# A change to a kernel

A Trainium2 kernel in raw Bass. Each change is traced through the code before it is run; then its result is given, and at the end why.

## The inputs

From the reference program:

~~~python
D_MODEL = 1024
BATCH = 1
SEQ = 256
DEPTH = 2
CHUNK = 64
Q_BLOCK = 128
RMS_EPS = 1e-6
FOX_HEADS = 4
FOX_HEAD_DIM = 64
DSA_HEADS = 4
DSA_HEAD_DIM = 64
DSA_KV_RANK = 128
IDX_HEADS = 8
IDX_HEAD_DIM = 32
IDX_TOPK = 256
RWKV_HEADS = 8
RWKV_HEAD_DIM = 64
RWKV_W_LORA = 64
RWKV_A_LORA = 64
RWKV_V_LORA = 32
RWKV_G_LORA = 128
RWKV_LN_EPS = 64e-5
FOX_W = FOX_HEADS * FOX_HEAD_DIM
DSA_W = DSA_HEADS * DSA_HEAD_DIM
RWKV_W = RWKV_HEADS * RWKV_HEAD_DIM
N_BRANCH = 3
GATE_W = N_BRANCH * D_MODEL
D_FF_DENSE = 2816
N_EXPERTS = 8
TOP_K_EXPERTS = 2
D_FF_EXPERT = 3584
FOX_COLS = (FOX_W, FOX_W, FOX_W, FOX_HEADS)
DSA_COLS = (DSA_W, DSA_KV_RANK, IDX_HEADS * IDX_HEAD_DIM, IDX_HEAD_DIM, IDX_HEADS)
RWKV_COLS = (RWKV_W, RWKV_W, RWKV_W, RWKV_W_LORA, RWKV_A_LORA, RWKV_G_LORA)
FOX_IN = sum(FOX_COLS)
DSA_IN = sum(DSA_COLS)
RWKV_IN = sum(RWKV_COLS)
D_IN = FOX_IN + DSA_IN + RWKV_IN + GATE_W
kernel_name = "hybrid_fox_dsa_rwkv7_moe_trunk"
~~~

The reference program's inputs, by name, type and shape:

~~~text
x: float32 [1, 256, 1024]
w_in: float32 [2, 1024, 6316]
b_gate: float32 [2, 3072]
g_mix: float32 [2, 1024]
fox_f_bias: float32 [2, 4]
dsa_kv_norm: float32 [2, 128]
dsa_w_uk: float32 [2, 4, 64, 128]
dsa_w_uv: float32 [2, 4, 128, 64]
rwkv_mu: float32 [2, 1792]
rwkv_w0: float32 [2, 512]
rwkv_w_up: float32 [2, 64, 512]
rwkv_a0: float32 [2, 512]
rwkv_a_up: float32 [2, 64, 512]
rwkv_g_up: float32 [2, 128, 512]
rwkv_k_k: float32 [2, 512]
rwkv_k_a: float32 [2, 512]
rwkv_r_k: float32 [2, 8, 64]
rwkv_ln_g: float32 [2, 512]
rwkv_ln_b: float32 [2, 512]
vres_down: float32 [1, 1024, 32]
vres_mu: float32 [1, 32]
vres_up: float32 [1, 32, 512]
vres_v0: float32 [1, 512]
p_fox: float32 [2, 256, 1024]
p_dsa: float32 [2, 256, 1024]
p_rwkv: float32 [2, 512, 1024]
w_out: float32 [2, 1024, 1024]
g_ffn: float32 [2, 1024]
ffn_w_gate: float32 [1, 1024, 2816]
ffn_w_up: float32 [1, 1024, 2816]
ffn_w_down: float32 [1, 2816, 1024]
router_w: float32 [1, 1024, 8]
router_b: float32 [1, 8]
moe_w_gate: float32 [1, 8, 1024, 3584]
moe_w_up: float32 [1, 8, 1024, 3584]
moe_w_down: float32 [1, 8, 3584, 1024]
g_final: float32 [1024]
~~~

## The kernel

This version passes the check below. Parts that the changes do not touch are left out, as marked.

~~~python
from contextlib import ExitStack
import concourse.bass as bass
from concourse import mybir
F32 = mybir.dt.float32
I32 = mybir.dt.int32
ALU = mybir.AluOpType
ACT = mybir.ActivationFunctionType
AX = mybir.AxisListType.X
PE_ENGINE = mybir.EngineType.PE
P = 128
D = 1024
KD = D // P
# ... lines 13 to 31 left out
NE = 8
FFE = 3584
NIT = 10
NPOS = 2 * NIT
LN_EPS = 64e-5
DECAY = 0.6065306597126334
# ... lines 38 to 42 left out
GROUPS = (NG, SCAP // 32)
NSLOT = sum(GROUPS)
NMAIN = NE // 2
HALVES = ((0, 512), (2048, 384))
NLOAD = 24
# ... lines 48 to 50 left out
FIN = (2, 5, 7, 0, 1, 4, 3, 6)
NSMALL = 17
def trunk(nc, a, out):
    ctx = ExitStack()
    with ctx:
# ... lines 56 to 93 left out
        tab = place("tab", [1, NPOS + 2], dt=I32)
# ... lines 95 to 98 left out
        cst = place("cst", [P, 8])
        junk = place("junk", [P, 1])
        tokr = place("tokr", [P, NT])
        fsq = place("fsq", [P, NT, 4])
        frs = place("frs", [P, NT])
# ... lines 104 to 125 left out
        grow = place("grow", [P, D], h0)
# ... lines 127 to 129 left out
        NS, NSE = 3, 8
# ... lines 131 to 206 left out
        xt = place("xt", [P, NT, D], r1)
# ... lines 208 to 210 left out
        ht = place("ht", [P, NT, D], mask0)
        xg = place("xg", [P, NG, KD, 32], lora0 + 4 * 2 * NG * 512)
        Ys = place("Ys", [P, NG, 256], norm0)
        assert mask0 + 4 * NT * D <= mask1 and norm0 + 4 * NG * 256 <= lora0
        E = overlay(moe0 + 4 * KD * 384 + 2048, end, [("SpT", [P, NG, T]), ("Sl", [P, NT, CAP]), ("Sp", [P, NT, NG, 4, 32]),
                                ("lg", [P, NT, NE]), ("mr", [P, NT, NE]), ("sl", [P, NT, NE]),
                                ("eqr", [P, NT, NE]), ("nr", [P, 4]),
                                ("gt", [P, NT, NE]), ("ex", [P, NT, NE]), ("pos", [P, NT, NE]),
                                ("tot", [P, NE]), ("ekey", [P, NE]), ("rank", [P, NE]),
                                ("small", [P, NE]), ("place2", [P, NE]), ("over", [P, NE]), ("extra", [P, NE]),
                                ("cb", [P, NE]), ("first", [P, NE]), ("capx", [P, NE]), ("count", [1, 2]),
                                ("eid", [P, NPOS]), ("base", [P, NPOS]),
                                ("posI", [P, NT, NPOS]), ("gateI", [P, NT, NPOS])])
        (SpT, Sl, Sp, lg, mr, sl, eqr, nr, gt, ex, pos) = (E[n] for n in (
            "SpT", "Sl", "Sp", "lg", "mr", "sl", "eqr", "nr", "gt", "ex", "pos"))
        H = overlay(h0 + 4 * KD * 384, ring0, [("beats", [P, NE, NE]), ("oh", [P, NPOS, NE]), ("ohx", [P, NPOS, NE]),
                                      ("ohf", [P, NPOS, NE]), ("pr", [P, NT, NPOS, NE])])
        beats, oh, ohx, ohf, pr = (H[n] for n in ("beats", "oh", "ohx", "ohf", "pr"))
        (tot, ekey, rank, small, place2, over, extra, cb, first, capx, count) = (E[n] for n in (
            "tot", "ekey", "rank", "small", "place2", "over", "extra", "cb", "first", "capx", "count"))
# ... lines 231 to 233 left out
        aT = [place(f"aT{g}", [P, 16, 32], at) for g, at in enumerate(
            (h0 + 4 * KD * 384, h0 + 4 * KD * 384 + 2048, moe0 + 4 * KD * 384))]
        banks = [ctx.enter_context(nc.psum_tensor(f"bank{i}", [P, 512], F32)) for i in range(8)]
        def sem(name):
            return ctx.enter_context(nc.semaphore(name))
        S = {n: sem(n) for n in (
            "consts", "rows_in", "gmix_in", "gmix", "tok_std", "tok_inv", "diag", "x_in", "smallw_in", "vecs", "sq_ready", "std_ready", "h_ready",
            "x_ready", "squares", "added", "fox_z", "fox_e", "fox_l", "fox_F", "max_ready", "exp_ready", "p_ready",
            "css", "cstd", "cn_ready", "sel_ready", "shift_ready", "k_ready", "tanh_ready", "masks", "amasks", "w_zero",
            "cum_ready", "ksq", "kinv", "kk_ready", "rk_ready", "exps_ready", "ar_ready", "ginv",
            "v_ready", "lo_ready", "t_first", "ti_ready", "t_copied", "x_copied", "gn_ready", "gsq", "gstd", "o_ready", "merged",
# ... lines 245 to 251 stand in the diff
        spare_full = [sem(f"spare_full{i}") for i in range(2)]
        bank_full = [sem(f"bank_full{i}") for i in range(8)]
        bank_done = [sem(f"bank_done{i}") for i in range(8)]
        def need(eng, name, value):
            assert value > 0
            eng.wait_ge(S[name], value)
        def stepper(eng, name):
            n = [0]
            def step(ins):
                ins.then_inc(S[name], 1)
                n[0] += 1
            def sync():
                if n[0]:
                    eng.wait_ge(S[name], n[0])
# ... lines 266 to 270 left out
        def open_bank(pe, name, b=None):
# ... lines 272 to 278 left out
            return banks[b]
        def close_bank(ins, name):
            ins.then_inc(bank_full[filling[name][0]], 1)
        def take(eng, name):
            b, n = filling[name]
            eng.wait_ge(bank_full[b], n)
            return banks[b]
# ... lines 286 to 291 left out
        loads = [0] * NSE
# ... lines 293 to 304 left out
        def ring_at(n):
            return (n + NS) % NSE
        def early(i, n):
            if n in SPARE[i]:
                k = SPARE[i][n]
                return spare[k], spare_full[k], 16 * (sum(list(SPARE[m].values()).count(k) for m in range(i))
                                                      + sum(SPARE[i].get(m) == k for m in range(n + 1)))
            q = RUN.index(NLOAD * i + n)
            si = ring_at(q)
            return slots[si], slot_full[si], 16 * (loads[si] + q // NSE + 1)
        def later_at(n):
            return ring_at(len(RUN) + n)
        early_loads = [sum(ring_at(q) == si for q in range(len(RUN))) for si in range(NSE)]
        w_in = a["w_in"]
        def c3(t, k, n):
            return t[:, 0:k * n].rearrange("p (k n) -> p k n", k=k)
# ... lines 321 to 324 left out
        def quarters(w, m):
            kind, c = MATS[m]
            if kind == "down":
                x_ = min(2, (FF - 512 * c) // 256)
                t = c3(w, 2 * x_, D)
                return [t[:, x_ * j:x_ * j + x_, 512 * i:512 * i + 512] for i, j in ((0, 0), (0, 1), (1, 0), (1, 1))]
            mh = min(256, (FF - 512 * c) // 2)
            t = c3(w, KD, 2 * mh)
            return [t[:, 4 * j:4 * j + 4, mh * i:mh * i + mh] for i, j in ((0, 0), (0, 1), (1, 0), (1, 1))]
        def mixes(m):
            kind, c = MATS[m]
            n = 512 if kind == "down" else min(256, (FF - 512 * c) // 2)
# ... lines 337 to 340 left out
        MATS = [(w, c) for c in range(NCH) for w in ("gate", "up")]
# ... lines 342 to 348 left out
        def _(pe):
# ... lines 350 to 367 left out
            def norm(n):
                if n:
                    b = open_bank(pe, f"st{n}")
                    for i, (kh, tt) in enumerate(QUADS):
                        pe.wait_ge(S["squares"], 4 * n + i + 1)
                        for k in range(4 * kh, 4 * kh + 4):
                            ins = mm(b[:, tt:tt + 1], nsq2[:, k, tt * P:(tt + 1) * P], ones[:, 0:1],
                                     start=i == 0 and k == 4 * kh, stop=i == 3 and k == 4 * kh + 3,
                                     skip_group_check=True)
                    close_bank(ins, f"st{n}")
            def token_sums(b, src, ks, first, last):
                for k in ks:
                    for tt in range(NT):
                        ins = mm(b[:, tt:tt + 1], src[:, k, tt * P:(tt + 1) * P], ones[:, 0:1],
                                 start=first and k == ks[0] and tt == 0, stop=last and k == ks[-1],
                                 skip_group_check=True)
# ... lines 384 to 388 left out
            def first_pair(name, w, n):
                b = v2(open_bank(pe, name))
                ks = (4, 5, 6, 7, 0, 1, 2, 3) if n else range(KD)
                for i, k in enumerate(ks):
                    if i in (0, 4):
                        pe.wait_ge(S["xr_ready"], (11 + i // 4) if n else 2 + i // 2)
# ... lines 395 to 421 left out
            for l in range(DEPTH):
# ... lines 423 to 627 left out
                for tt in range(NT):
                    b = v4(open_bank(pe, f"{l}vt{tt}"))
                    for j in range(4):
                        src = (mx[:, 8 + j] if l else vf[:, j])[:, tt * P:(tt + 1) * P]
# ... lines 632 to 716 left out
                def filler():
                    nm, src, off, g, j = fill.pop(0)
# ... lines 719 to 749 left out
                for c in range(NC):
# ... lines 751 to 770 left out
                    if c < NC - 1:
# ... lines 772 to 778 left out
                        for j in range(4):
                            for u in range(2):
                                ins = mm(bz[hs(u), j * HD:(j + 1) * HD], bt[hs(q), tt, head(u, j)],
                                         SA[hs(q), tt, col(u, j)], start=False, stop=j == 3,
                                         skip_group_check=True)
# ... lines 784 to 898 left out
                if l == 0:
# ... lines 900 to 928 left out
                    def plain(n, between=None):
# ... lines 930 to 932 left out
                        if n == 0:
                            pe.wait_ge(S["xr_ready"], 6)
                        block_of(o[:, 0], a11, lambda k: t[:, k, 0:P])
                        if n == 0:
                            between()
                            pe.wait_ge(S["xr_ready"], 8)
                        close_bank(block_of(o[:, 1], a12, lambda k: t[:, 4 + k, 0:P]), f"dm{n}b0")
                    def mixed_first(n):
# ... lines 941 to 943 left out
                        pe.wait_ge(S["mix_ready"], 4 * n + 4)
                        pe.wait_ge(S["h_ready"], KD + 4)
                        block_of(o3[:, 1], s4, lambda k: h[:, 4 + k, P:T])
                        pe.wait_ge(S["hd_ready"], 2)
# ... lines 948 to 950 left out
                        pe.wait_ge(S["hd_ready"], 3)
                        close_bank(block_of(bank7(n, 1)[:, 0], s2, lambda k: hd[:, 0, k, :]), f"dm{n}b1")
                        pe.wait_ge(S["hd_ready"], 4)
                        close_bank(block_of(o3[:, 0], a22, lambda k: hd[:, 2, k, :]), f"dm{n}b3")
                    def mixed(n):
# ... lines 956 to 959 left out
                        pe.wait_ge(S["mix_ready"], 4 * n + 3)
# ... lines 961 to 965 left out
                        pe.wait_ge(S["mix_ready"], 4 * n + 4)
# ... lines 967 to 979 left out
                    for n in range(NGU, len(MATS)):
# ... lines 981 to 984 left out
                        final = n == len(MATS) - 1
                        pe.wait_ge(S["hid_mix"], 4 * (c + 1))
                        def product(i, w, rhs):
# ... lines 988 to 993 left out
                            for r in range(4):
                                for k in range(x_):
                                    ins = mm(v4(banks[i])[:, r, :], w[:, k, r * P:r * P + P], rhs[:, k, :],
                                             start=new and r == 0 and k == 0, stop=final and r == 3 and k == x_ - 1,
                                             skip_group_check=True)
# ... lines 999 to 1005 left out
                        pe.wait_ge(S["mix_ready"], 4 * n + 3)
# ... lines 1007 to 1012 left out
                        pe.wait_ge(S["mix_ready"], 4 * n + 4)
                        ins = product(6, s4, hall[:, hi, P:T])
                        if not final:
                            ins.then_inc(S["dense_used"], 1)
# ... lines 1017 to 1023 left out
            def hold_clock(n):
                for i in range(n):
                    mm(banks[filling["1xo3"][0]][:, 0:T], ident[:, :], x[:, i, :], start=True, stop=True)
# ... lines 1027 to 1030 left out
            mm(b[:, 0:2 * NE].rearrange("p (t e) -> p t e", t=NT), upto[:, :], sl[:, :, :],
               start=True, stop=False, skip_group_check=True)
            mm(b[:, NE:3 * NE].rearrange("p (t e) -> p t e", t=NT), ones[:, :],
               sl[:, 0:1, :].broadcast_to([P, NT, NE]), start=False, stop=False, skip_group_check=True)
            close_bank(mm(b[:, 2 * NE:3 * NE], ones[:, :], sl[:, 1, :], start=False, stop=True,
                          skip_group_check=True), "cn")
# ... lines 1037 to 1048 left out
            def gather(ng):
                for g in range(ng):
                    for tt in range(NT):
                        for p in range(4):
                            ins = mm(banks[g][32 * p:32 * p + 32, 0:256].rearrange("s (b c) -> s b c", c=32),
# ... lines 1054 to 1056 left out
            def scatter(ng):
                for j in range(2):
                    for g in range(ng):
                        for p in range(4):
                            ins = mm(v2(banks[SCAT[p]])[:, j, :], Ys[32 * p:32 * p + 32, g, j * P:(j + 1) * P],
                                     SpT[32 * p:32 * p + 32, g, :], start=g == 0, stop=g == ng - 1)
                            if j == 1 and g == ng - 1:
                                ins.then_inc(S["s_full"], 1)
            def token_rows(n):
                tt, p = n // 4, n % 4
                for k in range(2 * p, 2 * p + 2):
                    mm(banks[FIN[n]][:, (k % 2) * P:(k % 2) * P + P], x[:, k, tt * P:(tt + 1) * P], ident[:, :],
                       start=k % 2 == 0, stop=False, skip_group_check=True)
            def item(s, i, j, last=False, hint=False, first=False):
                ng, ahead, marked = GROUPS[s], GROUPS[1 - s], None
                half_at = (2 * NG * s, 2 * NG * s + ng)
                def slot(n):
                    if first:
                        room, full, count = early(2 * i + s, n)
                        pe.wait_ge(full, count)
                        return room
                    si, r = later_at(n), n // NSE
                    pe.wait_ge(slot_full[si], i * 96 + 16 * (loads[si] + early_loads[si] + 3 * s - 6 + r + 1))
                    return slots[si]
# ... lines 1081 to 1091 left out
                def project(full, n0, width, b0, free, between=None):
                    for q in range(4):
# ... lines 1094 to 1097 left out
                        w = c3(slot(n0 + q), 2, 4 * width)
                        for g in range(ng):
                            if q == 0 and free is not None:
                                free(g)
                            for kk in range(2):
                                k = 2 * q + kk
                                for p in range(4):
                                    o = banks[b0 + g][32 * p:32 * p + 32, 0:width]
                                    ins = mm(o.rearrange("s (q x) -> s q x", q=4), xg[:, g, k, :],
                                             rows_of(w[:, kk, :], p), start=k == 0, stop=k == KD - 1)
# ... lines 1108 to 1113 stand in the diff
                    for g in range(ng):
                        if q == 0:
                            pe.wait_ge(S["aT_done"], i * 10 + (half_at[half] + g + 1))
                            if half == 0 and g == 2 and j is not None:
                                added(4)
                        o = banks[7][:, 0:256] if g == 2 else banks[6][:, 256 * g:256 * g + 256]
                        for b in range(nb_):
                            for p in range(4):
                                ins = mm(o[32 * p:32 * p + 32, :], aT[g][:, nb_ * q + b, :],
                                         w[:, b, 256 * p:256 * p + 256],
                                         start=half == 0 and q == 0 and b == 0 and g != 1,
                                         stop=half == 1 and q == 3 and b == nb_ - 1, skip_group_check=True)
                        if half == 1 and q == 3 and g == 1 and ng > 2:
                            ins.then_inc(S["d_full"], 1)
                    ins.then_inc(S["slots_used"], 1)
                def selection_t(ng):
                    for g in range(ng):
                        o = banks[4][:, 0:256] if g == 2 else banks[3][:, 256 * g:256 * g + 256]
# ... lines 1132 to 1143 left out
                project("up_full", 4, 512, 3, None if j is None else up_bank)
                project("gate_full", 8, 384, 0, gate_bank_again)
                if last:
                    added(4)
                for q in range(4):
                    down(0, 12, q)
                    if last and q < 3:
# ... lines 1151 to 1157 stand in the diff
                    if last and q == 1:
                        token_rows(4)
                        token_rows(5)
                    if last and q == 2:
                        pe.wait_ge(S["spt_done"], i * 3 + 3)
                        token_rows(6)
                    if hint and q == 2:
                        marked = pe.mark_branch_hint_location()
                if not last:
# ... lines 1167 to 1174 left out
            pe.wait_ge(S["tab_ready"], 2)
            rounds = pe.value_load(tab[0:1, NPOS:NPOS + 1], min_val=1, max_val=NIT - 1)
# ... lines 1177 to 1179 left out
            with nc.body("item_loop", valid_engines=[PE_ENGINE]):
                j = nc.snap(item_reg, min_val=1, max_val=NIT - 1)
# ... lines 1182 to 1186 left out
            item(1, rounds, rounds, last=True)
            pe.wait_ge(S["ys_act"], rounds * 2 + 2)
            last = GROUPS[-1]
            for tt in range(NT):
                if tt:
                    token_rows(7)
                for g in range(last):
                    for p in range(4):
                        ins = mm(banks[FIN[4 * tt + p]][:, 0:256],
                                 SpT[32 * p:32 * p + 32, g, tt * P:(tt + 1) * P], Ys[32 * p:32 * p + 32, g, :],
                                 start=False, stop=g == last - 1, skip_group_check=True)
                        if g == last - 1:
                            ins.then_inc(S["fin_full"], 1)
        @block.sync
        def _(sp):
            def vec(tile, row, ap):
                n = ap.shape[0]
                sp.dma_start(rows[row:row + n, tile, :], ap).then_inc(S["rows_in"], 16)
            def lk(ap):
                return ap.rearrange("l (k p) -> (l k) p", p=P)
            sp.dma_start(xt[:, :, :], a["x"][0].rearrange("(t p) d -> p t d", p=P)).then_inc(S["x_in"], 16)
            sp.dma_start(rows[0:16, 0, :], lk(a["g_mix"])).then_inc(S["gmix_in"], 16)
            def load(name, width, views):
                s, n = load_at[name]
                if (s, n - 1) in before:
                    sm, v = before[(s, n - 1)]
                    sp.wait_ge(sm, v)
                for i, (dst, src) in enumerate(views(slots[s])):
                    assert i == 0
                    sp.dma_start(dst, src).then_inc(slot_full[s], 16)
            before = {load_at[n]: released[n] for n in released}
            def columns(l, c0, n):
                src = w_in[l].rearrange("(k p) n -> p k n", p=P)[:, :, c0:c0 + n]
                return lambda t: [(c3(t, KD, n), src)]
# ... lines 1221 to 1239 left out
            for l in range(DEPTH):
                L = f"{l}"
                load(L + "w0", 512, columns(l, FOX0, 512))
                if l == 0:
# ... lines 1244 to 1256 left out
                    sp.dma_start(b_rt[:, :], a["router_b"].broadcast_to([P, NE])).then_inc(S["rows_in"], 16)
                s, n = load_at[L + "w1"]
                if (s, n - 1) in before:
                    sm, v = before[(s, n - 1)]
                    sp.wait_ge(sm, v)
                w = c3(slots[s], KD, 300)
                wv = w_in[l].rearrange("(k p) n -> p k n", p=P)
                sp.dma_start(w[:, :, 0:260], wv[:, :, FOX0 + 512:FOX0 + 772]).then_inc(slot_full[s], 16)
                sp.dma_start(w[:, :, 260:300], wv[:, :, DSA0 + 640:DSA0 + 680]).then_inc(S["w_tok"], 16)
                load(L + "w2", 384, columns(l, DSA0, 384))
                if l == 0:
                    need(sp, "fb_zero", 1)
                    need(sp, "w_zero", 2)
                    for dst, src in small:
                        sp.dma_start(dst, src, allow_slow_non_contiguous=True).then_inc(S["smallw_in"], 16)
# ... lines 1272 to 1280 left out
                sp.wait_ge(sm, v)
                w = c3(slots[s], 4, D)
                sp.dma_start(w[:, 0:2, :], a["p_fox"][l].rearrange("(k p) n -> p k n", p=P)).then_inc(S["pa_half"], 16)
                sp.dma_start(w[:, 2:4, :], a["p_dsa"][l].rearrange("(k p) n -> p k n", p=P)).then_inc(slot_full[s], 16)
                def paced(name, part, k, src, after):
                    s, n = load_at[name]
                    sm, v = before[(s, n - 1)]
                    sp.wait_ge(sm, v)
                    w = c3(slots[s], k, SLOT // k)
                    k0 = k // 4
                    for i in range(4):
                        if after[i]:
                            take(sp, after[i])
                        ins = sp.dma_start(w[:, k0 * i:k0 * i + k0, :], src[:, k0 * i:k0 * i + k0, :])
# ... lines 1295 to 1298 left out
                paced(L + "g5", "g5_part", KD, w_in[l].rearrange("(k p) n -> p k n", p=P)[:, :, GATE0 + 2560:GATE0 + 3072],
                      (None, f"{l}z3", f"{l}x4", f"{l}z4"))
                paced(L + "pb", "pb_part", 4, a["p_rwkv"][l].rearrange("(k p) n -> p k n", p=P),
                      (f"{l}SA0", f"{l}Z0", f"{l}Z1", f"{l}Z2"))
                for s in range(2):
                    src = a["w_out"][l].rearrange("(k p) n -> p k n", p=P)[:, :, 512 * s:512 * s + 512]
                    load(f"{l}wo{s}", 512, lambda t: [(c3(t, KD, 512), src)])
                if l == 0:
                    ld, st0 = loop_fill["d"]
                    srcs = {w: a[f"ffn_w_{w}"][0].rearrange("(k p) n -> p k n", p=P) for w in ("gate", "up", "down")}
                    for n, (kind, c) in enumerate(MATS):
                        t, sm, v = loop_fill["w"][n]
                        cols = min(512, FF - 512 * c)
                        if n >= 4:
                            sp.wait_ge(*dense_free[n - 4])
                        elif n:
                            si = (st0 + n - 1) % NS
                            sp.wait_ge(*before[(si, ld[si])])
                        else:
                            sp.wait_ge(S["merged"], 4)
                        if kind == "down":
                            dst, src = c3(t, cols // P, D), srcs[kind][:, 4 * c:4 * c + cols // P, :]
                        else:
                            dst, src = c3(t, KD, cols), srcs[kind][:, :, 512 * c:512 * c + cols]
                        sp.dma_start(dst, src).then_inc(sm, 16)
# ... lines 1324 to 1326 left out
                            before[(si, loop_fill["w"][n][2] // 16)] = dense_free[n]
            mg = a["moe_w_gate"][0].rearrange("e (k p) n -> e p k n", p=P)
            mu = a["moe_w_up"][0].rearrange("e (k p) n -> e p k n", p=P)
            md = a["moe_w_down"][0]
            def first_place(n):
                return early(0, n)[0:2]
            def second_place(n):
# ... lines 1334 to 1340 stand in the diff
                    nb_ = width // P
                    for q in range(4):
                        room, full = where(n)
                        if t_ is md:
                            r0 = c0 + nb_ * P * q
                            src = t_[bass.ds(e, 1), r0:r0 + nb_ * P, :].rearrange("o (p j) n -> o p j n", j=nb_)
                            dst = c3(room, nb_, D)
                        else:
# ... lines 1349 to 1355 stand in the diff
                m = NLOAD * i + n
                if n in SPARE[i]:
                    before = [NLOAD * o + q for o in range(2) for q in SPARE[o]
                              if SPARE[o][q] == SPARE[i][n] and NLOAD * o + q < m]
                else:
                    before = [RUN[RUN.index(m) - NSE]]
                if before:
                    sp.wait_ge(S["slots_used"], before[-1] + 1)
            def first_free(n):
                if n == NSE - NS:
                    for g in range(4):
                        need_sb(sp, f"1xo{g}")
                if n == NSE:
                    need_sb(sp, "rt")
                    for i in range(4):
                        need_sb(sp, f"ht{i // 2}{i % 2}")
                if n >= NSE:
# ... lines 1373 to 1379 stand in the diff
            expert(second, second_free, second_place)
            sp.dma_start(grow[:, :], a["g_final"].rearrange("(o d) -> o d", o=1).broadcast_to([P, D])
                         ).then_inc(S["g_row"], 16)
            with sp.Fori(1, rest) as i:
                e = sp.value_load(tab[0:1, bass.ds(i + 1, 1)], min_val=0, max_val=NE - 1)
# ... lines 1385 to 1392 stand in the diff
        def _(gp):
            count, sync = stepper(gp, "pool_step")
            def step(ins):
                count(ins)
                sync()
            sel = nc.gpsimd.affine_select
            nc.gpsimd.memset(fbias[:, :], 0.0).then_inc(S["fb_zero"], 1)
# ... lines 1400 to 1405 left out
            step(nc.gpsimd.memset(cst[:, 0:1], 0.0))
            step(nc.gpsimd.memset(cst[:, 1:2], EPS))
            step(nc.gpsimd.memset(cst[:, 2:3], 1e-12))
            step(nc.gpsimd.memset(cst[:, 3:4], LN_EPS))
            step(nc.gpsimd.memset(cst[:, 4:5], 1.0))
            nc.gpsimd.memset(cst[:, 5:6], 0.0).then_inc(S["consts"], 1)
            def masks():
# ... lines 1413 to 1449 left out
                step(nc.gpsimd.memset(jb[:, 0:2 * NMAIN], 1.0))
                step(nc.gpsimd.memset(jb[:, 2 * NMAIN:], 1001.0))
                for k in range(NIT - NMAIN):
                    j = 2 * (NMAIN + k)
# ... lines 1454 to 1456 left out
                for e in range(1, NE):
                    step(nc.gpsimd.memset(keyb[:, e:e + 1], float(-e)))
                nc.gpsimd.memset(cst[:, 5:6], 0.0).then_inc(S["masks"], 1)
# ... lines 1460 to 1467 left out
            nc.gpsimd.memset(cst[:, 5:6], 0.0).then_inc(S["amasks"], 1)
            for l in range(DEPTH):
                if l == 0:
                    nc.gpsimd.memset(ftok[:, :, :], 0.0).then_inc(S["f_w"], 1)
# ... lines 1472 to 1509 left out
        def _(act):
# ... lines 1511 to 1518 left out
            def norm_sq(n, dst, x_part):
                for g in range(4):
                    x_part(g)
                    A(dst[:, 2 * g:2 * g + 2, :], x[:, 2 * g:2 * g + 2, :], ACT.Square,
                      scale=1 / 32).then_inc(S["squares"], 1)
                step(A(junk[:, :], cst[:, 4:5], ACT.Sqrt))
            def dense_sq():
                for i, (kh, tt) in enumerate(QUADS):
                    need_sb(act, ("da4", "da1", "da5", "da6")[i])
                    q = (slice(0, P), slice(4 * kh, 4 * kh + 4), slice(tt * P, tt * P + P))
                    A(nsq2[q], x[q], ACT.Square, scale=1 / 32).then_inc(S["squares"], 1)
                step(A(junk[:, :], cst[:, 4:5], ACT.Sqrt))
            def norm_tok():
# ... lines 1532 to 1537 left out
                A(tokr[:, :], tokr[:, :], ACT.Sqrt, bias=cst[:, 1:2]).then_inc(S["tok_std"], 1)
                for i, (tt, g) in enumerate(XPARTS):
                    act.wait_ge(S["xr_ready"], i + 1)
# ... lines 1541 to 1544 left out
            def exps(n, l):
                for part, buf in enumerate((L0, L1b)):
                    need(act, "max_ready", 2 * n + part + 1)
                    for hh in range(4):
                        A(buf[:, hh, :], buf[:, hh, :], ACT.Exp, bias=st[:, 2 * (n % 2) + part, 1, hh:hh + 1],
                          scale=0.125, accum_out=st[:, 2 * (n % 2) + part, 2, hh:hh + 1]
                          ).then_inc(S["exp_ready"], 1)
            for l in range(DEPTH):
# ... lines 1553 to 1570 left out
                A(ccs[:, :], b[:, 0:T], ACT.Square, scale=KV ** -0.5).then_inc(S["css"], 1)
# ... lines 1572 to 1578 left out
                A(ft[:, :], ft[:, :], ACT.Exp, scale=-1.0).then_inc(S["fox_e"], 1)
                need(act, "fox_e", l + 1)
                A(ft[:, :], ft[:, :], ACT.Ln, bias=cst[:, 4:5]).then_inc(S["fox_l"], 1)
# ... lines 1582 to 1656 left out
                A(em[:, :, :].rearrange("p j (c t) -> p j c t", c=NC), cumc[:, :, :, 1:], ACT.Exp,
                  scale=DECAY).then_inc(S["exps_ready"], 1)
# ... lines 1659 to 1689 left out
                for g in range(2):
                    need_sb(act, f"{l}gm{g}")
                    A(ysq[:, 2 * g:2 * g + 2, :], ym[:, 2 * g:2 * g + 2, :], ACT.Square, scale=0.125).then_inc(S["gsq"], 1)
                b = take(act, L + "gv")
                done(A(ginv[:, :], b[:, 0:T], ACT.Sqrt, bias=cst[:, 3:4]), L + "gv")
# ... lines 1695 to 1701 left out
                if l == 0:
                    norm_std(2 * l + 1)
                    def first_product(n):
# ... lines 1705 to 1708 left out
                        A(p1[:, n % 2, 0:w], b[:, 0:w], ACT.Copy).then_inc(S["p1_done"], 1)
                    for c in range(NCH):
# ... lines 1711 to 1713 left out
                        A(cgu[0][:, 0:w], cgu[0][:, 0:w], ACT.Silu).then_inc(S["sig_done"], 1)
# ... lines 1715 to 1719 left out
                    done(A(fin7[:, 0, :], b[:, :], ACT.Copy), "da0")
            b = take(act, "rt")
            A(rst[:, :], b[:, 2 * NE:2 * NE + NT], ACT.Sqrt, bias=cst[:, 1:2]).then_inc(S["std_tok"], 1)
            need(act, "rs_tok", 1)
            for tt in range(NT):
                for g in range(2):
                    evac(f"ht{tt}{g}", ht[:, tt, 512 * g:512 * g + 512], scale=rst[:, tt:tt + 1])
# ... lines 1727 to 1730 left out
            def selection(s, i):
                act.wait_ge(S["spt_full"], i * 3 + (2 * s + 1))
                A(SpT[:, 0:2, :], v2(banks[3]), ACT.Copy).then_inc(S["spt_done"], 1)
                if s == 0:
                    act.wait_ge(S["spt_full"], i * 3 + 2)
                    A(SpT[:, 2, :], banks[4][:, 0:256], ACT.Copy).then_inc(S["spt_done"], 1)
            def item(s, i, j=None, last=False):
                ng = GROUPS[s]
                if j is not None:
                    selection(1 - s, j)
                def silu(half):
                    width = HALVES[half][1]
                    for g in range(ng):
                        if g < ng - 1:
                            act.wait_ge(S["gate_full"], i * 6 + (4 * s + (ng - 1) * half + g + 1))
                        else:
                            act.wait_ge(S["slots_used"], i * (2 * NLOAD) + (NLOAD * s + (4, 12)[half]))
                        if half:
                            act.wait_ge(S["av_done"], i * 10 + (NG + 2 * NG * s + g + 1))
                        elif s:
                            act.wait_ge(S["av_done"], i * 10 + (2 * NG + g + 1))
                        else:
                            act.wait_ge(S["av_done"], i * 10 + min(g + 2, NG))
                        A(gs[:, g, 0:width], banks[g][:, 0:width], ACT.Silu).then_inc(S["gs_done"], 1)
                silu(0)
# ... lines 1756 to 1761 stand in the diff
                    act.wait_ge(S["d_full"], i + 1)
                A(Ys[:, 0:2, :], v2(banks[6]), ACT.Copy).then_inc(S["ys_act"], 1)
            item(0, 0)
            act.wait_ge(S["tab_ready"], 2)
            rounds = act.value_load(tab[0:1, NPOS:NPOS + 1], min_val=1, max_val=NIT - 1)
            with act.Fori(0, rounds) as j:
# ... lines 1768 to 1774 stand in the diff
                    A(sq[:, 4 * tt + p, :], banks[FIN[4 * tt + p]][:, 0:256], ACT.Square, scale=1 / 32,
# ... lines 1776 to 1781 stand in the diff
            tt_ = V.tensor_tensor
            step, sync = stepper(dve, "vector_step")
            def col(t, c):
                return t[:, c:c + 1]
            need(dve, "consts", 1)
            def factor(n):
# ... lines 1788 to 1791 left out
                V.reciprocal(tokr[:, :], tokr[:, :]).then_inc(S["tok_inv"], 1)
# ... lines 1793 to 1796 left out
            def raw_part(o, i, g0, m):
                n = i.shape[2]
                tt_(o, i, VA[:, g0:g0 + m].unsqueeze(2).broadcast_to([P, m, n]), ALU.mult).then_inc(S["xr_ready"], 1)
# ... lines 1800 to 1805 left out
            dve.wait_ge(S["xr_ready"], 4)
# ... lines 1807 to 1828 left out
            def scores(l, nm, n, mask):
# ... lines 1830 to 1841 left out
                for part, (buf, nk) in enumerate(((L0, P), (L1b, T))):
                    s_ = st[:, 2 * (n % 2) + part]
                    need(dve, "exp_ready", 8 * n + 4 * part + 4)
                    step(V.reciprocal(s_[:, 3, :], s_[:, 2, :]))
# ... lines 1846 to 1848 left out
            for l in range(DEPTH):
# ... lines 1850 to 1897 left out
                for r in range(TOPK // 8):
                    for qt in range(NT):
                        src = (sc if r == 0 else wk)[:, qt, 0:nks[qt]]
                        step(V.max(m8[:, qt, :], src))
                    sync()
                    if r < TOPK // 8 - 1:
                        for qt in range(NT):
                            src = (sc if r == 0 else wk)[:, qt, 0:nks[qt]]
# ... lines 1906 to 1933 left out
                def shift(t0, t1, last=None, out=None):
# ... lines 1935 to 1937 left out
                    for t in range(t0, t1):
# ... lines 1939 to 1941 left out
                        if last and t == t1 - 1:
                            ins.then_inc(S[last], 1)
# ... lines 1944 to 1956 left out
                else:
                    V.memset(cst[:, 7:8], 0.0).then_inc(S["shift_ready"], 1)
# ... lines 1959 to 1982 left out
                V.memset(cst[:, 7:8], 0.0).then_inc(S["cum_ready"], 1)
                need_sb(dve, L + "ks")
                V.reciprocal(kinv[:, :], kinv[:, :]).then_inc(S["kinv"], 1)
# ... lines 1986 to 2114 left out
                V.reciprocal(ginv[:, :], ginv[:, :]).then_inc(S["ginv"], 1)
# ... lines 2116 to 2144 left out
                if l == 0:
                    def mix(n, part):
# ... lines 2147 to 2149 left out
                        if part == 0:
# ... lines 2151 to 2153 left out
                            tt_(s1, a21, a22, ALU.add).then_inc(S["mix_ready"], 1)
                            tt_(s3, a11, a21, ALU.subtract).then_inc(S["mix_ready"], 1)
                        else:
                            dve.wait_ge(S["mix_ready"], 4 * n + 1)
                            tt_(s2, s1, a11, ALU.subtract).then_inc(S["mix_ready"], 1)
                            dve.wait_ge(S["mix_ready"], 4 * n + 3)
                            tt_(s4, a12, s2, ALU.subtract).then_inc(S["mix_ready"], 1)
# ... lines 2161 to 2181 left out
                V.memset(cst[:, 6:7], 0.0).then_inc(S["x_ready"], 1)
                if l == 0:
# ... lines 2184 to 2192 left out
                    def combine(n):
# ... lines 2194 to 2207 left out
                        else:
                            dve.wait_ge(S["p1_done"], n - 1)
# ... lines 2210 to 2219 left out
                    for n in range(NGU):
# ... lines 2221 to 2224 left out
                        if n % 2:
                            x_ = 2 if c < NCH - 1 else 1
                            dve.wait_ge(S["sig_done"], c + 1)
# ... lines 2228 to 2267 left out
                    dve.wait_ge(S["xr_ready"], 12)
            need(dve, "std_tok", 1)
            V.reciprocal(rst[:, :], rst[:, :]).then_inc(S["rs_tok"], 1)
            need(dve, "rs_tok", 1)
            b = take(dve, "rt")
            for t in range(NT):
                ins = V.scalar_tensor_tensor(out=lg[:, t, :], in0=b[:, t * NE:(t + 1) * NE], scalar=rst[:, t:t + 1],
# ... lines 2275 to 2291 left out
            def pick(where, ng, c0=0):
                for t in range(NT):
                    ins = V.tensor_scalar(Sl[:, t, 0:32 * ng], iota[:, c0:c0 + 32 * ng], where(t), None, ALU.is_equal)
                return ins
            V.memset(cst[:, 6:7], 0.0).then_inc(S["av_done"], 3)
            b = take(dve, "cn")
            pv = b[:, 0:2 * NE].rearrange("p (t e) -> p t e", t=2)
            step(tt_(pos[:, :, :], pv, sl[:, :, :], ALU.mult))
            done(V.tensor_copy(tot[:, :], b[:, 2 * NE:3 * NE]), "cn")
# ... lines 2301 to 2307 left out
            def turn_slots(g):
                V.transpose(xg[:, g, :, :].rearrange("p k c -> p (k c)"), banks[g][:, 0:256]).then_inc(S["xg_done"], 1)
# ... lines 2310 to 2315 left out
            step(tt_(beats[:, :, :], ekey[:, :].unsqueeze(1).broadcast_to([P, NE, NE]),
                     ekey[:, :].unsqueeze(2).broadcast_to([P, NE, NE]), ALU.is_gt))
# ... lines 2318 to 2321 left out
            step(V.tensor_scalar(small[:, :], rank[:, :], NMAIN - 0.5, None, ALU.is_gt))
            step(V.tensor_scalar(place2[:, :], rank[:, :], 2.0, None, ALU.mult))
            sync()
            step(V.scalar_tensor_tensor(out=place2[:, :], in0=small[:, :], scalar=1.0 - 2 * NMAIN, in1=place2[:, :],
# ... lines 2326 to 2335 left out
            step(V.tensor_tensor_scan(cb[:, :], extra[:, :], extra[:, :], 0.0, ALU.add, ALU.max))
            sync()
            need(dve, "route_e", 2)
            step(tt_(gt[:, :, :], sl[:, :, :], ex[:, :, :], ALU.mult))
            sync()
            step(V.tensor_reduce(out=nr[:, 2:4], in_=gt[:, :, :], op=ALU.add, axis=AX))
            sync()
            step(V.reciprocal(nr[:, 2:4], nr[:, 2:4]))
# ... lines 2344 to 2350 stand in the diff
            def by_expert(t):
                return t.unsqueeze(2).broadcast_to([P, NPOS, NE])
            step(tt_(oh[:, :, :], by_expert(iota[:, 0:NPOS]), by_place(place2[:, :]), ALU.is_equal))
            step(tt_(ohx[:, :, :], by_expert(kj[:, :]), by_place(cb[:, :]), ALU.is_lt))
            sync()
            V.tensor_copy(tab[0:1, NPOS:NPOS + 2], count[:, :]).then_inc(S["tab_ready"], 1)
            step(tt_(ohf[:, :, :], by_expert(kj[:, :]), by_place(first[:, :]), ALU.is_lt))
# ... lines 2358 to 2365 left out
            step(tt_(ohf[:, :, :], oh[:, :, :], by_place(iota[:, 0:NE]), ALU.mult))
# ... lines 2367 to 2371 left out
            V.tensor_copy(tab[0:1, 0:NPOS], eid[0:1, :]).then_inc(S["tab_ready"], 1)
            for src, dst in ((pos, posI), (gt, gateI)):
                step(tt_(pr[:, :, :, :], oh[:, :, :].unsqueeze(1).broadcast_to([P, NT, NPOS, NE]),
                         src[:, :, :].unsqueeze(2).broadcast_to([P, NT, NPOS, NE]), ALU.mult))
                sync()
                step(V.tensor_reduce(out=dst[:, :, :], in_=pr[:, :, :, :], op=ALU.add, axis=AX))
                sync()
            step(tt_(posI[:, :, :], posI[:, :, :], base[:, :].unsqueeze(1).broadcast_to([P, NT, NPOS]), ALU.subtract))
            sync()
            def item(s, i, j, last=False):
                ng, ahead = GROUPS[s], GROUPS[1 - s]
                half_at = (2 * NG * s, 2 * NG * s + ng)
                slots4 = iota[:, 0:32 * ng].rearrange("p (g c) -> p g c", c=32).unsqueeze(2).broadcast_to([P, ng, 4, 32])
                def at(t, tt, n):
                    c = i * 2 + (s + n)
                    return t[:, tt, c:c + 1] if j is None else t[:, tt, bass.ds(c, 1)]
                def act_up(half):
                    width = HALVES[half][1]
                    for g in range(ng):
                        if g < ng - 1:
                            dve.wait_ge(S["up_full"], i * 6 + (4 * s + (ng - 1) * half + g + 1))
                        else:
                            dve.wait_ge(S["slots_used"], i * (2 * NLOAD) + (NLOAD * s + (8, 20)[half]))
                        dve.wait_ge(S["gs_done"], i * 10 + (half_at[half] + g + 1))
                        tt_(by_row(av[:, g, 0:width]), by_slot(gs[:, g, 0:width]), by_slot(banks[3 + g][:, 0:width]),
                            ALU.mult).then_inc(S["av_done"], 1)
                        dve.wait_ge(S["av_done"], i * 10 + (NG + half_at[half] + g + 1))
                        V.transpose(aT[g][:, 0:width // 32, :].rearrange("p b c -> p (b c)"),
                                    av[:, g, 0:width]).then_inc(S["aT_done"], 1)
                if j is not None:
                    for p in range(4):
                        dve.wait_ge(S["s_full"], i * 8 + (p + 1) if s else j * 8 + (p + 5))
                        o = x[:, 2 * p:2 * p + 2, :]
                        tt_(o, o, v2(banks[SCAT[p]]), ALU.add).then_inc(S["x_done"], 1)
                if not last:
# ... lines 2407 to 2409 left out
                for t in range(NT):
                    ins = V.tensor_scalar(Sp[:, t, 0:ng, :, :], slots4, at(posI, t, 0), at(gateI, t, 0),
# ... lines 2412 to 2415 left out
                if ng > 2:
                    dve.wait_ge(S["slots_used"], i * (2 * NLOAD) + NLOAD)
                    V.tensor_copy(Ys[:, 2, :], banks[7][:, 0:256]).then_inc(S["ys_dve"], 1)
                if not last:
                    for g in range(ahead):
                        dve.wait_ge(S["xg_full"], i * 5 + (NG + 2 * s + g + 1))
                        turn_slots(g)
            item(0, 0, None)
            dve.wait_ge(S["tab_ready"], 2)
            rounds = dve.value_load(tab[0:1, NPOS:NPOS + 1], min_val=1, max_val=NIT - 1)
            with dve.Fori(0, rounds) as j:
                item(1, j, j)
                item(0, j + 1, j)
# ... lines 2429 to 2443 stand in the diff
        "p_rwkv", "w_out", "g_ffn", "ffn_w_gate", "ffn_w_up", "ffn_w_down", "router_w", "router_b",
        "moe_w_gate", "moe_w_up", "moe_w_down", "g_final"]
def kernel(**inputs):
    import numpy as _np
    import concourse.bacc as _bacc
    from concourse import mybir as _mybir
    from concourse.bass_utils import run_bass_kernel_spmd as _run
# ... lines 2451 to 2456 left out
    o = nc.dram_tensor("out_0", (1, T, D), F32, kind="ExternalOutput").ap()
# ... lines 2458 to 2460 left out
~~~

## The check

Each version is built for the chip and then run in the instruction-level simulator with its race detector on. The run must end, and the outputs must be finite and agree with the reference within bounds. A version can fail by a data race, a semaphore race, a deadlock, NaN or inf, wrong values, a read of memory that it has not written, or a refusal by the build. The simulator fills memory that was never written with NaN and refuses most reads of bytes that still belong to an earlier tile.

## Change 1, to the kernel above

~~~diff
--- before.py
+++ after.py
@@ -245,7 +245,7 @@
             "rel_used", "hid_ready", "gates_in", "hT_done", "route", "route_e", "route_x",
             "route_g", "route_n", "xw_ready", "std_tok", "rs_tok", "route_c", "sel_item",
             "out_tok", "stored", "vector_step", "scalar_step", "pool_step",
-            "tab_ready", "g_row", "fin_full", "fin_sq", "fin_sum", "xslot_full", "xr_ready", "dense_used", "mix_ready", "hd_ready", "hid_mix", "p1_done", "sig_done", "fin_ready", "x_final", "pa_half", "f_w", "g5_part", "pb_part", "w_tok", "fb_zero",
+            "tab_ready", "g_row", "end_full", "grown", "fin_inv", "out_act", "fin_full", "fin_sq", "fin_sum", "xslot_full", "xr_ready", "dense_used", "mix_ready", "hd_ready", "hid_mix", "p1_done", "sig_done", "fin_ready", "x_final", "pa_half", "f_w", "g5_part", "pb_part", "w_tok", "fb_zero",
             "slots_used", "gate_full", "gs_done", "up_full", "av_done", "t_full", "aT_done", "d_full",
             "ys_act", "ys_dve", "xg_full", "xg_done", "spt_full", "spt_done", "s_full", "x_done")}
         slot_full = [sem(f"slot_full{i}") for i in range(NSE)]
@@ -1108,6 +1108,18 @@
                             if q == 3 and g < ng - 1:
                                 ins.then_inc(S[full], 1)
                         ins.then_inc(S["slots_used"], 1)
+                def down_end(n0):
+                    nb_ = HALVES[1][1] // P
+                    w = c3(slot(n0 + 3), nb_, D)
+                    for b in range(nb_):
+                        if b == nb_ - 1:
+                            need(pe, "end_full", 16)
+                        for g in range(ng):
+                            for p in range(4):
+                                ins = mm(banks[6][32 * p:32 * p + 32, 256 * g:256 * g + 256], aT[g][:, nb_ * 3 + b, :],
+                                         w[:, b, 256 * p:256 * p + 256], start=False, stop=b == nb_ - 1,
+                                         skip_group_check=True)
+                    ins.then_inc(S["slots_used"], 1)
                 def down(half, n0, q):
                     nb_ = HALVES[half][1] // P
                     w = c3(slot(n0 + q), nb_, D)
@@ -1151,7 +1163,10 @@
                         token_rows(q)
                 project("up_full", 16, 384, 3, None)
                 for q in range(4):
-                    down(1, 20, q)
+                    if last and q == 3:
+                        down_end(20)
+                    else:
+                        down(1, 20, q)
                     if last and q == 0:
                         selection_t(ng)
                         token_rows(3)
@@ -1334,7 +1349,7 @@
                 return early(1, n)[0:2]
             def later_place(n):
                 return slots[later_at(n)], slot_full[later_at(n)]
-            def expert(e, free, where):
+            def expert(e, free, where, last=False):
                 n = 0
                 for t_, half in ((mg, 0), (mu, 0), (mg, 1), (md, 0), (mu, 1), (md, 1)):
                     c0, width = HALVES[half]
@@ -1349,7 +1364,12 @@
                             src = t_[bass.ds(e, 1), :, 2 * q:2 * q + 2, c0:c0 + 4 * width]
                             dst = c3(room, 2, 4 * width)
                         free(n)
-                        sp.dma_start(dst, src.rearrange("o p k n -> (o p) k n")).then_inc(full, 16)
+                        src = src.rearrange("o p k n -> (o p) k n")
+                        if last and n == NLOAD - 1:
+                            sp.dma_start(dst[:, 0:nb_ - 1, :], src[:, 0:nb_ - 1, :]).then_inc(full, 16)
+                            sp.dma_start(dst[:, nb_ - 1:nb_, :], src[:, nb_ - 1:nb_, :]).then_inc(S["end_full"], 16)
+                        else:
+                            sp.dma_start(dst, src).then_inc(full, 16)
                         n += 1
             sp.wait_ge(S["merged"], 8)
             def held(n, i):
@@ -1373,7 +1393,7 @@
                     held(n, 0)
             expert(0, first_free, first_place)
             sp.wait_ge(S["tab_ready"], 2)
-            rest = sp.value_load(tab[0:1, NPOS + 1:NPOS + 2], min_val=1, max_val=NPOS - 1)
+            rest = sp.value_load(tab[0:1, NPOS + 1:NPOS + 2], min_val=1, max_val=NPOS - 2)
             second = sp.value_load(tab[0:1, 1:2], min_val=0, max_val=NE - 1)
             def second_free(n):
                 held(n, 1)
@@ -1385,8 +1405,13 @@
                 def free(n):
                     sp.wait_ge(S["slots_used"], i * NLOAD + (NLOAD + n - NSE + 1))
                 expert(e, free, later_place)
+            final = sp.value_load(tab[0:1, bass.ds(rest + 1, 1)], min_val=0, max_val=NE - 1)
+            def free_final(n):
+                sp.wait_ge(S["slots_used"], rest * NLOAD + (NLOAD + n - NSE + 1))
+            expert(final, free_final, later_place, last=True)
             for tt in range(NT):
-                sp.wait_ge(S["out_tok"], 4 * tt + 4)
+                sp.wait_ge(S["out_tok"], tt + 1)
+                sp.wait_ge(S["out_act"], tt + 1)
                 sp.dma_start(out[0, tt * P:(tt + 1) * P, :], xt[:, tt, :]).then_inc(S["stored"], 16)
             sp.wait_ge(S["stored"], 16 * NT)
         @block.gpsimd
@@ -1756,6 +1781,7 @@
                 silu(1)
                 if last:
                     selection(s, i)
+                    A(junk[:, :], cst[:, 4:5], ACT.Sqrt)
                 if s:
                     act.wait_ge(S["slots_used"], i * (2 * NLOAD) + 2 * NLOAD)
                 else:
@@ -1768,7 +1794,6 @@
                 item(1, j, j)
                 item(0, j + 1, j)
             item(1, rounds, rounds, last=True)
-            A(junk[:, :], cst[:, 4:5], ACT.Sqrt)
             for tt in range(NT):
                 for p in range(4):
                     need(act, "fin_full", 4 * tt + p + 1)
@@ -1776,6 +1801,9 @@
                       accum_out=fsq[:, tt, p:p + 1]).then_inc(S["fin_sq"], 1)
                 need(act, "fin_sum", tt + 1)
                 A(frs[:, tt:tt + 1], frs[:, tt:tt + 1], ACT.Sqrt, bias=cst[:, 1:2]).then_inc(S["fin_ready"], 1)
+                need(act, "fin_inv", tt + 1)
+                need(act, "grown", 4 * tt + 4)
+                A(xt[:, tt, 512:D], xt[:, tt, 512:D], ACT.Copy, scale=frs[:, tt:tt + 1]).then_inc(S["out_act"], 1)
         @block.vector
         def _(dve):
             V = nc.vector
@@ -2344,7 +2372,7 @@
             sync()
             step(tt_(gt[:, :, :], gt[:, :, :], nr[:, 2:4].unsqueeze(2).broadcast_to([P, NT, NE]), ALU.mult))
             step(V.tensor_scalar(count[:, 0:1], cb[0:1, NE - 1:NE], NMAIN - 1.0, None, ALU.add))
-            step(V.tensor_scalar(count[:, 1:2], cb[0:1, NE - 1:NE], 2.0, 2.0 * NMAIN - 1.0, ALU.mult, ALU.add))
+            step(V.tensor_scalar(count[:, 1:2], cb[0:1, NE - 1:NE], 2.0, 2.0 * NMAIN - 2.0, ALU.mult, ALU.add))
             step(tt_(first[:, :], cb[:, :], extra[:, :], ALU.subtract))
             def by_place(t):
                 return t.unsqueeze(1).broadcast_to([P, NPOS, NE])
@@ -2429,15 +2457,18 @@
             item(1, rounds, rounds, last=True)
             need(dve, "g_row", 16)
             for t in range(NT):
+                for p in range(4):
+                    need(dve, "fin_full", 4 * t + p + 1)
+                    tt_(xt[:, t, 256 * p:256 * p + 256], banks[FIN[4 * t + p]][:, 0:256], grow[:, 256 * p:256 * p + 256],
+                        ALU.mult).then_inc(S["grown"], 1)
                 need(dve, "fin_sq", 4 * t + 4)
                 V.tensor_reduce(out=frs[:, t:t + 1], in_=fsq[:, t, :], op=ALU.add, axis=AX).then_inc(S["fin_sum"], 1)
                 need(dve, "fin_ready", t + 1)
-                step(V.reciprocal(frs[:, t:t + 1], frs[:, t:t + 1]))
-                sync()
-                for p in range(4):
-                    V.scalar_tensor_tensor(out=xt[:, t, 256 * p:256 * p + 256], in0=banks[FIN[4 * t + p]][:, 0:256],
-                                           scalar=frs[:, t:t + 1], in1=grow[:, 256 * p:256 * p + 256],
-                                           op0=ALU.mult, op1=ALU.mult).then_inc(S["out_tok"], 1)
+                V.reciprocal(frs[:, t:t + 1], frs[:, t:t + 1]).then_inc(S["fin_inv"], 1)
+                need(dve, "fin_inv", t + 1)
+                need(dve, "grown", 4 * t + 4)
+                V.tensor_scalar(xt[:, t, 0:512], xt[:, t, 0:512], frs[:, t:t + 1], None,
+                                ALU.mult).then_inc(S["out_tok"], 1)
 _INS = ["x", "w_in", "b_gate", "g_mix", "fox_f_bias", "dsa_kv_norm", "dsa_w_uk", "dsa_w_uv", "rwkv_mu",
         "rwkv_w0", "rwkv_w_up", "rwkv_a0", "rwkv_a_up", "rwkv_g_up", "rwkv_k_k", "rwkv_k_a", "rwkv_r_k",
         "rwkv_ln_g", "rwkv_ln_b", "vres_down", "vres_mu", "vres_up", "vres_v0", "p_fox", "p_dsa",
~~~

### Trace

1. Hunks in order.
   - Semaphores `end_full`, `grown`, `fin_inv`, `out_act` are added.
   - `down_end` is a PE form of the last quarter, on bank 6, `aT` and slot 23.
   - It is called when `last and q == 3`.
   - `expert` gains `last`, which splits load 23 into two DMAs on `full` and `end_full`.
   - The `rest` bound becomes NPOS-2, and a `final` expert follows the loop.
   - The store waits change to `out_tok` and `out_act`.
   - The ACT Sqrt on `junk` moves into the last `item`.
   - ACT gains a Copy that scales `xt[:, tt, 512:D]`.
   - `count[:, 1:2]` drops by one.
   - The DVE tail multiplies `banks[FIN[..]]` by `grow` into `xt` first, then scales `xt[:, t, 0:512]`.

2. Expert count. Is any expert lost or loaded twice?
   - `rounds` is cb + NMAIN - 1 with NMAIN = 4, so there are 2·rounds + 2 = 2cb + 8 items.
   - The old `rest` was 2cb + 7. `Fori(1, rest)` loaded `tab[i + 1]` for items 2 to 2cb + 7.
   - The new `rest` is 2cb + 6. The loop loads items 2 to 2cb + 6, and `tab[rest + 1]` is item 2cb + 7.
   - For cb = 0 the loop runs i = 1..5, loading items 2..6, and `final` is item 7. For rounds = 9 there are 20 items, `rest` is 18 = NPOS - 2, and `tab[19]` lies inside the 22 entries.
   - The free wait at `rest * NLOAD + (NLOAD + n - NSE + 1)` is the loop's formula with i = `rest`, so slot reuse keeps its condition.

3. Split load.
   - The order mg, mu, mg, md, mu, md at four quarters each puts n = 23 at `md`, half 1, q = 3, where `nb_` = 384/128 = 3.
   - The two DMAs write blocks 0:2 and 2:3 of the same slot. Both follow `free(n)`, and each signals a full 16 on its own semaphore.
   - The slot's `full` count still rises by 16 once, so PE's `slot(23)` count is unchanged. Could blocks 0 and 1 be read early? `slot(n0 + 3)` waits for them. Block 2 is read only after `need(pe, "end_full", 16)`, and `end_full` has no other increment in the diff.

4. `down_end` against `down(1, 20, 3)`.
   - The same 12 block and row matmuls run per group, with b outside g. `start=False` keeps the accumulation opened in half 0, and `stop` falls on b = 2.
   - The last `item` has s = 1. ACT evacuates only `v2(banks[6])`, and DVE evacuates bank 7 only if `ng > 2`, so two groups fit `256 * g`.
   - The `aT_done` waits belong to q = 0, which still goes through `down`.
   - One `slots_used` increment follows the last matmul. ACT's wait for `i * 48 + 48` is met, so nothing hangs here.

5. Moved Sqrt.
   - It reads `cst` and writes `junk`, as before, now ahead of the Ys copy.
   - It sits after `selection` on the same queue. No printed line between its old and new positions uses `junk`.

6. Tail semaphores, t = 0.
   - DVE raises `grown` to 4 and waits `fin_sq` 4. It reduces to `frs` and raises `fin_sum` to 1.
   - ACT takes the Sqrt and raises `fin_ready`. DVE's reciprocal raises `fin_inv` to 1.
   - ACT waits `fin_inv` 1 and `grown` 4 and scales columns 512:1024. DVE waits both and scales 0:512.
   - The store needs `out_tok` 1 and `out_act` 1. At t = 1 the values are 8, 8, 2, 2.
   - No cycle appears: `grown` needs only PE's `fin_full` and the earlier `g_row`.
   - Each in-place half of `xt` has one writer after `grown`, and both halves are waited on before the store.
   - `frs[:, 1]` written while ACT reads `frs[:, 0]` is a different column.

7. New operands.
   - `tt_` takes one PSUM input and one SBUF input, which is within VectorE's limit of one tensor input from PSUM. Its output is fp32 SBUF.
   - `ACT.Copy` with a [P, 1] scale is an affine the Trainium skill's ScalarE page allows.
   - Arithmetic: (y·g)·(1/std) equals the old product up to rounding.

8. First write of `xt`. It used to follow `fin_ready`; it now follows `fin_full` 1.
   - PE reaches that matmul only after `ys_act` at `rounds * 2 + 2`, which follows the last `slots_used`. Slot readers and the ACT work before Ys are therefore finished.
   - The address of `sq` is on an unprinted line, so no claim is made about it.

9. PSUM banks in the tail. Does DVE share a bank with ACT?
   - ACT: `need(act, "fin_full", 4 * tt + p + 1)`, then Square on `banks[FIN[4 * tt + p]][:, 0:256]`.
   - DVE: `need(dve, "fin_full", 4 * t + p + 1)`, then `tt_` on `banks[FIN[4 * t + p]][:, 0:256]`.
   - At t = 0, p = 0 both wait for 1 and both read bank 2 across all 128 partitions. At p = 1 both read bank 5, at p = 2 bank 7, at p = 3 bank 0.
   - Before the change, DVE read these banks only after `fin_sq` 4t + 4 and `fin_ready`, so every Square had ended. In the new order the `fin_sq` wait comes after the four multiplies, and nothing in between orders the pair.
   - At t = 1, p = 3 the shape repeats on bank 6.

10. Is a read against a read harmless? No byte changes, so an ordinary hazard check on writes would let it go.
   - The Trainium skill's PSUM page says otherwise for banks: two engines on one bank and quadrant at once raise PSUM_COLLISION, ScalarE read with VectorE read included, and colliding readers mostly get wrong data.
   - Both streams are released by the same increment and run for 256 elements, so overlap is the expected schedule.
   - Remaining places: PE's t = 1 matmuls write other banks than the t = 0 readers use, since FIN holds eight distinct banks.

11. Weighing. The loads, counts, split quarter and tail handshakes close. The one uncovered access is the DVE multiply beside the ACT Square on each FIN bank. It is unordered by the printed lines and likely on every schedule. The forecast is a PSUM bank conflict there, first at bank 2. The doubt is whether the detector counts two reads; if it does not, the version should pass.

Verdict before the run: it fails with a data race (chance of passing: 45 in 100).

### Result

The version failed with a data race.

~~~text
PsumBankConflict: PSUM bank conflict (core 0): Activation READ(bank2) and the earlier DVE READ(bank2) both use PSUM bank 2, partitions 0-31, and nothing orders them: the earlier instruction is DVE instruction #913 and engine Activation is only synchronized with DVE instructions through #912.
Prior Instruction I-13080 : DVE TensorTensor wait:S[fin_full]>=1 out=[dt.float32@xt_191_set:[[2048, 128], [1, 256]]] in=[dt.float32@bank2_set:[[512, 128], [1, 256]], dt.float32@grow_91_set:[[1024, 128], [1, 256]]] op=AluOpType.mult  update:S[grown]++1
Current Instruction I-11143 : ACT Activation wait:S[fin_full]>=1 out=[dt.float32@sq_92_set:[[2048, 128], [1, 256]], dt.float32@fsq_71_set:[[8, 128], [1, 1]]] in=[dt.float32@bank2_set:[[512, 128], [1, 256]], 0, 0.03125, 0] func=ActivationFunctionType.Square  update:S[fin_sq]++1
~~~

## Trying a fix

Step 9 found this fault. The message ties it to bank 2: DVE instruction #913, the `mult` released by `fin_full` at 1, beside the ACT `Square` released by that same count, with Activation synchronized with DVE only through #912. A repair that keeps both engines' reads of each bank must order each pair. Waiting in DVE for that part's `fin_sq` covers all eight `FIN` banks.

~~~diff
--- before.py
+++ after.py
@@ -2459,5 +2459,5 @@
             for t in range(NT):
                 for p in range(4):
-                    need(dve, "fin_full", 4 * t + p + 1)
+                    need(dve, "fin_sq", 4 * t + p + 1)
                     tt_(xt[:, t, 256 * p:256 * p + 256], banks[FIN[4 * t + p]][:, 0:256], grow[:, 256 * p:256 * p + 256],
                         ALU.mult).then_inc(S["grown"], 1)
~~~

Each DVE multiply now starts after the ACT Square of the same bank, which itself waited for `fin_full`, so PE's result is also covered through ACT. ACT's squares wait for nothing that DVE raises within the same `t`, and its t = 1 squares need only t = 0 values, so no cycle forms. The counts run 1 to 8. The remaining risk is a later fault in the tail, such as the unprinted address of `sq` against the earlier write of `xt`; it weighs little. Chance of passing: 88 in 100.

The patched version passed the check.

The run confirms that the patched version passes the check; it was not run on a chip. The patch cures the fault, since the Square itself raises the `fin_sq` count that DVE waits for. It gives up only the freedom of a multiply to start before the Square on its own bank has ended. The order could also have been supplied in ACT, by waiting for `grown` before each Square. No hunk of the change was tested alone.

## Why change 1 failed

The deciding rule is in the Trainium skill's PSUM page: two engines on one bank and quadrant need an order, reads included. That page measured ScalarE-read with VectorE-read raising `PSUM_COLLISION` on trn2, with mostly wrong data, so a chip would be harmed when the reads overlap; this kernel on a chip: not run. Before the change, DVE's reads came after `fin_sq` 4t + 4 and `fin_ready`, so all four Squares of that t had finished.

The trace in hindsight. The forecast was right, with the right cause. Step 9 decided it, and step 10 gave the rule that reads count.

The message shows that the order is missing; it does not measure how often the reads overlap. The doubt in step 11, "whether the detector counts two reads", is settled: the message reports READ against READ.

Step 8 left the address of `sq` open, as that line is not printed. The patched version keeps the load split, `down_end`, the counts and the moved Sqrt unchanged, and its pass supports steps 2 to 5 in the simulator.

To carry over. When a consumer of a PSUM bank is moved ahead of a wait on another engine's read of that bank, check that some wait still orders the two reads, since ScalarE and VectorE reads of one bank and quadrant conflict even though neither writes.
